# FFN input products: partial sums of the seven-product block scheme chained inside PSUM banks, with the combining and scaling steps rewritten to match

A Trainium2 kernel in Tile, reviewed for correctness before it was run.

## The reference

~~~python
import jax, jax.numpy as jnp
from jax import lax
import numpy as np
D_MODEL = 1024
BATCH = 1
SEQ = 1024
DEPTH = 2
N_MIXERS = 2
N_HGRN_LAYERS = (DEPTH + 1) // 2
N_ATTN_LAYERS = DEPTH // 2
HGRN_EXPAND = 128
HGRN_HEADS = D_MODEL // HGRN_EXPAND
HGRN_KEY_DIM = HGRN_EXPAND
HGRN_VAL_DIM = D_MODEL // HGRN_HEADS
HGRN_QK_WIDTH = HGRN_HEADS * HGRN_KEY_DIM
HGRN_V_WIDTH = HGRN_HEADS * HGRN_VAL_DIM
HGRN_IN_WIDTH = 2 * HGRN_QK_WIDTH + 2 * HGRN_V_WIDTH
HGRN_CHUNK = 64
ATTN_HEAD_DIM = 128
DILATED_GROUPS = ((128, 1), (512, 4), (2048, 16))
HEADS_PER_GROUP = 4
N_GROUPS = len(DILATED_GROUPS)
ATTN_HEADS = HEADS_PER_GROUP * N_GROUPS
ATTN_WIDTH = ATTN_HEADS * ATTN_HEAD_DIM
ROPE_THETA = 10000.0
D_FF = ((8 * D_MODEL // 3 + 255) // 256) * 256
NORM_EPS = 1e-6
kernel_name = "hgrn2_dilated_swa_interleaved_trunk"
def rmsnorm(x, gain):
    xf = x.astype(jnp.float32)
    y = xf * lax.rsqrt(jnp.mean(xf * xf, axis=-1, keepdims=True) + NORM_EPS)
    return (y * gain.astype(jnp.float32)).astype(x.dtype)
def rope_tables(seq_len):
    inv_freq = 1.0 / (ROPE_THETA ** (jnp.arange(0, ATTN_HEAD_DIM, 2, dtype=jnp.float32) / ATTN_HEAD_DIM))
    pos = jnp.arange(seq_len, dtype=jnp.float32)
    ang = pos[:, None] * inv_freq[None, :]
    return jnp.cos(ang)[:, None, :], jnp.sin(ang)[:, None, :]
def apply_rope(x, cos, sin):
    xf = x.astype(jnp.float32)
    x1, x2 = jnp.split(xf, 2, axis=-1)
    out = jnp.concatenate([x1 * cos - x2 * sin, x2 * cos + x1 * sin], axis=-1)
    return out.astype(x.dtype)
def hgrn2_mixer(u, w_in, lower_bound, out_gain, w_out):
    B, S, _ = u.shape
    H, K, V, C = HGRN_HEADS, HGRN_KEY_DIM, HGRN_VAL_DIM, HGRN_CHUNK
    proj = u @ w_in
    q, f, i, g = jnp.split(proj, [HGRN_QK_WIDTH, 2 * HGRN_QK_WIDTH, 2 * HGRN_QK_WIDTH + HGRN_V_WIDTH], axis=-1)
    lb = lower_bound.astype(jnp.float32)
    forget = lb + (1.0 - lb) * jax.nn.sigmoid(f.astype(jnp.float32))
    key = 1.0 - forget
    log_f = jnp.log(forget)
    query = jax.nn.silu(q.astype(jnp.float32))
    value = i.astype(jnp.float32)
    def to_chunks(t, d):
        return t.reshape(B, S // C, C, H, d).transpose(1, 0, 3, 2, 4)
    xs = (to_chunks(query, K), to_chunks(key, K), to_chunks(value, V), to_chunks(log_f, K))
    causal = jnp.tril(jnp.ones((C, C), dtype=bool))[:, :, None]
    def chunk_step(state, inp):
        qc, kc, vc, gc = inp
        b = jnp.cumsum(gc, axis=2)
        o_inter = jnp.einsum('bhck,bhkv->bhcv', qc * jnp.exp(b), state)
        diff = b[:, :, :, None, :] - b[:, :, None, :, :]
        decay = jnp.exp(jnp.where(causal, diff, -jnp.inf))
        scores = jnp.einsum('bhtk,bhsk,bhtsk->bhts', qc, kc, decay)
        o_intra = jnp.einsum('bhts,bhsv->bhtv', scores, vc)
        b_last = b[:, :, -1, :]
        k_to_end = kc * jnp.exp(b_last[:, :, None, :] - b)
        new_state = jnp.exp(b_last)[..., None] * state + jnp.einsum('bhck,bhcv->bhkv', k_to_end, vc)
        return new_state, o_inter + o_intra
    state0 = jnp.zeros((B, H, K, V), dtype=jnp.float32)
    _, o = lax.scan(chunk_step, state0, xs)
    o = o.transpose(1, 0, 3, 2, 4).reshape(B, S, H, V)
    o = rmsnorm(o, out_gain)
    o = o * jax.nn.silu(g.astype(jnp.float32)).reshape(B, S, H, V)
    return o.reshape(B, S, H * V).astype(u.dtype) @ w_out
def dilated_window_group(q, k, v, window, dilation):
    B, S, Hg, D = q.shape
    span = window // dilation
    L = S // dilation
    nb = -(-L // span)
    Lp = nb * span
    def to_blocks(t):
        t = t.reshape(B, L, dilation, Hg, D).transpose(0, 2, 3, 1, 4)
        t = jnp.pad(t, ((0, 0), (0, 0), (0, 0), (0, Lp - L), (0, 0)))
        return t.reshape(B, dilation, Hg, nb, span, D)
    qb, kb, vb = to_blocks(q), to_blocks(k), to_blocks(v)
    def with_prev(t):
        prev = jnp.pad(t, ((0, 0), (0, 0), (0, 0), (1, 0), (0, 0), (0, 0)))[:, :, :, :-1]
        return jnp.concatenate([prev, t], axis=4)
    kw, vw = with_prev(kb), with_prev(vb)
    scores = jnp.einsum('bdhnqe,bdhnke->bdhnqk', qb, kw, preferred_element_type=jnp.float32) * (D ** -0.5)
    blk = jnp.arange(nb)[:, None, None] * span
    qpos = blk + jnp.arange(span)[None, :, None]
    kpos = blk - span + jnp.arange(2 * span)[None, None, :]
    mask = (kpos <= qpos) & (kpos >= qpos - span) & (kpos >= 0)
    scores = jnp.where(mask, scores, -jnp.inf)
    m = jnp.max(scores, axis=-1, keepdims=True)
    p = jnp.exp(scores - m)
    l = jnp.sum(p, axis=-1, keepdims=True)
    out = jnp.einsum('bdhnqk,bdhnke->bdhnqe', p, vw.astype(jnp.float32)) / l
    lse = (m + jnp.log(l))[..., 0]
    out = out.reshape(B, dilation, Hg, Lp, D)[:, :, :, :L].transpose(0, 3, 1, 2, 4).reshape(B, S, Hg, D)
    lse = lse.reshape(B, dilation, Hg, Lp)[:, :, :, :L].transpose(0, 3, 1, 2).reshape(B, S, Hg)
    return out, lse
def dilated_attention_mixer(u, w_qkv, w_out, cos, sin):
    B, S, _ = u.shape
    qkv = (u @ w_qkv).reshape(B, S, 3, ATTN_HEADS, ATTN_HEAD_DIM)
    q = apply_rope(qkv[:, :, 0], cos, sin)
    k = apply_rope(qkv[:, :, 1], cos, sin)
    v = qkv[:, :, 2]
    outs, lses = [], []
    for gi, (window, dilation) in enumerate(DILATED_GROUPS):
        hs = slice(gi * HEADS_PER_GROUP, (gi + 1) * HEADS_PER_GROUP)
        o_g, lse_g = dilated_window_group(q[:, :, hs], k[:, :, hs], v[:, :, hs], window, dilation)
        outs.append(o_g)
        lses.append(lse_g)
    o = jnp.stack(outs, axis=2)
    lse = jnp.stack(lses, axis=2)
    alpha = jax.nn.softmax(lse, axis=2)
    o = (o * alpha[..., None]).reshape(B, S, ATTN_WIDTH).astype(u.dtype)
    return o @ w_out
def swiglu_ffn(u, w_in, w_down):
    gate, up = jnp.split(u @ w_in, 2, axis=-1)
    return (jax.nn.silu(gate) * up) @ w_down
def setup_inputs(seed: int = 0) -> dict:
    key = jax.random.key(seed)
    ks = jax.random.split(key, 13)
    f32 = jnp.float32
    def dense(k, shape, fan_in):
        return jax.random.normal(k, shape, f32) * (fan_in ** -0.5)
    def gain(k, shape):
        return 1.0 + 0.02 * jax.random.normal(k, shape, f32)
    return {
        "x": jax.random.normal(ks[0], (BATCH, SEQ, D_MODEL), f32),
        "norm_mix": gain(ks[1], (DEPTH, D_MODEL)),
        "norm_ffn": gain(ks[2], (DEPTH, D_MODEL)),
        "hgrn_w_in": dense(ks[3], (N_HGRN_LAYERS, D_MODEL, HGRN_IN_WIDTH), D_MODEL),
        "hgrn_lb_logits": 0.5 * jax.random.normal(ks[4], (DEPTH + 1, HGRN_QK_WIDTH), f32),
        "hgrn_out_norm": gain(ks[5], (N_HGRN_LAYERS, HGRN_VAL_DIM)),
        "hgrn_w_out": dense(ks[6], (N_HGRN_LAYERS, HGRN_V_WIDTH, D_MODEL), HGRN_V_WIDTH),
        "attn_w_qkv": dense(ks[7], (N_ATTN_LAYERS, D_MODEL, 3 * ATTN_WIDTH), D_MODEL),
        "attn_w_out": dense(ks[8], (N_ATTN_LAYERS, ATTN_WIDTH, D_MODEL), ATTN_WIDTH),
        "ffn_w_in": dense(ks[9], (DEPTH, D_MODEL, 2 * D_FF), D_MODEL),
        "ffn_w_down": dense(ks[10], (DEPTH, D_FF, D_MODEL), D_FF),
        "final_norm": gain(ks[11], (D_MODEL,)),
    }
def reference(x, norm_mix, norm_ffn, hgrn_w_in, hgrn_lb_logits, hgrn_out_norm, hgrn_w_out,
              attn_w_qkv, attn_w_out, ffn_w_in, ffn_w_down, final_norm):
    lb_table = jnp.cumsum(jax.nn.softmax(hgrn_lb_logits.astype(jnp.float32), axis=0), axis=0)
    cos, sin = rope_tables(x.shape[1])
    h = x
    for layer in range(DEPTH):
        u = rmsnorm(h, norm_mix[layer])
        if layer % N_MIXERS == 0:
            a = layer // N_MIXERS
            mix = hgrn2_mixer(u, hgrn_w_in[a], lb_table[layer], hgrn_out_norm[a], hgrn_w_out[a])
        else:
            a = layer // N_MIXERS
            mix = dilated_attention_mixer(u, attn_w_qkv[a], attn_w_out[a], cos, sin)
        h = h + mix
        h = h + swiglu_ffn(rmsnorm(h, norm_ffn[layer]), ffn_w_in[layer], ffn_w_down[layer])
    return rmsnorm(h, final_norm)
_drawn_inputs = setup_inputs
def setup_inputs(seed=0):
    import zlib
    import numpy as np
    out = dict(_drawn_inputs(seed))
    spreads = {}
    factors = {'norm_mix': 3.075, 'norm_ffn': 2.955, 'hgrn_out_norm': 3.924, 'final_norm': 2.826}
    for name, (base, spread) in spreads.items():
        noise = np.random.default_rng([zlib.crc32(name.encode()), seed]).standard_normal(out[name].shape)
        drawn = base * np.exp(spread * noise) if base else spread * noise
        out[name] = __import__('jax').numpy.asarray(drawn.astype(out[name].dtype))
    for name, factor in factors.items():
        out[name] = (out[name] * factor).astype(out[name].dtype)
    return out
~~~

## The kernel before

This version passed the check below.

~~~python
import math
from contextlib import ExitStack
import concourse.bass as bass
import concourse.tile as tile
from concourse import mybir
from concourse._compat import with_exitstack
F32 = mybir.dt.float32
F32R = mybir.dt.float32r
U8 = mybir.dt.uint8
AF = mybir.ActivationFunctionType
ALU = mybir.AluOpType
AX = mybir.AxisListType
P = 128
T = 1024
D = 1024
KT = D // P
H = 8
NH = 12
DFF = 2816
NF = DFF // P
FBLOCKS = (7, 8, 7)
FULL = ((0, 512), (512, 1024))
XCUTS = (FULL, ((0, 1024),))
KEEP = 2
LAST = (((0, 512),), ((512, 768),), ((768, 1024),))
STAGES = (1, 4, 16)
NMASK = 3 * len(STAGES) + 1
EPS = 1e-6
NEG = -1e38
SCALE = P ** -0.5
C_GAIN, C_FINAL, C_OUT, C_LB, C_N = 0, 32, 40, 41, 65
K_ID, K_BAND, K_DIAG, K_COS, K_SIN, K_LM = 0, 128, 384, 512, 1536, 2560
K_N = K_LM + NMASK * P
@with_exitstack
def trunk_kernel(ctx, tc, x, cols, consts, w_in, w_hout, w_qkv, w_aout, w_ffn, w_down, out):
    nc = tc.nc
    cp = ctx.enter_context(tc.tile_pool(name="cp", bufs=1))
    gp = ctx.enter_context(tc.tile_pool(name="gp", bufs=1))
    sp = ctx.enter_context(tc.tile_pool(name="sp", bufs=8))
    pmm = ctx.enter_context(tc.tile_pool(name="pmm", bufs=4, space=bass.MemoryType.PSUM))
    pax = ctx.enter_context(tc.tile_pool(name="pax", bufs=4, space=bass.MemoryType.PSUM))
    dp = ctx.enter_context(tc.tile_pool(name="dp", bufs=1, space=bass.MemoryType.DRAM))
    slots = {"wr": 2, "wx": 2, "wh": 3, "wl": 3, "ws": 4, "va": 16, "vb": 12, "vc": 8}
    def big(tag, name, dt=F32):
        return gp.tile([P, T], dt, tag=tag, name=name, bufs=slots[tag])
    def small(name, n):
        return sp.tile([P, n], F32, tag=f"s{n}", name=name, bufs=2 if n > 8 else 8)
    def mmps(name):
        return pmm.tile([P, 512], F32, tag="mm", name=name)
    def axps(name):
        return pax.tile([P, 512], F32, tag="ax", name=name)
    def hs(hh):
        return slice(hh * 512, hh * 512 + 512)
    def cs(c):
        return slice(c * P, c * P + P)
    def load_raw(src, n, name, tag="wr"):
        raw = big(tag, f"r_{name}")
        nc.sync.dma_start(raw[:, 0:n], src)
        return raw
    col = cp.tile([P, C_N], F32, name="col")
    xt = []
    early = {}
    for k in range(KT):
        t = big("vc", f"x{k}")
        if k == 0:
            nc.sync.dma_start(col[:], cols)
            early["f0"] = big("wr", "r_f0")
            nc.sync.dma_start(early["f0"][:, 0:256], w_in[H][:, 0:256])
        for a, b in XCUTS[k > 0]:
            nc.sync.dma_start(t[:, a:b], x[k][:, a:b])
        xt.append(t)
        if k == 0:
            nc.sync.dma_start(early["f0"][:, 256:D], w_in[H][:, 256:D])
        if k == 2:
            early["q0"] = load_raw(w_in[0], D, "q0")
    kon = cp.tile([P, K_COS], F32, name="kon")
    nc.sync.dma_start(kon[:], consts[:, 0:K_COS])
    ident = kon[:, K_ID:K_ID + P]
    band = kon[:, K_BAND:K_BAND + 2 * P]
    diag64 = kon[:, K_DIAG:K_DIAG + P]
    ones = cp.tile([P, P], F32, name="ones")
    nc.vector.memset(ones[:], 1.0)
    onesr = cp.tile([P, P], F32R, name="onesr")
    nc.vector.tensor_copy(onesr[:], ones[:])
    half = cp.tile([P, 8], F32, name="half")
    nc.vector.memset(half[:], -0.5)
    def split_w(src, n, name, cuts=()):
        hi = big("wh", f"h_{name}", F32R)
        lo = big("wl", f"l_{name}", F32R)
        for a, b in zip((0, *cuts), (*cuts, n)):
            nc.scalar.copy(hi[:, a:b], src[:, a:b])
            nc.vector.tensor_sub(lo[:, a:b], src[:, a:b], hi[:, a:b].bitcast(F32))
        return hi, lo
    def load_w(src, n, name, tag="wr"):
        raw = early.pop(name, None)
        if raw is None:
            raw = load_raw(src, n, name, tag)
        return split_w(raw[:, 0:n], n, name, (256,) if name == "f0" else ())
    def mm3(ps, whi, wlo, off, vs, first=True, last=True, cols=FULL):
        n = len(vs)
        for i, (vh, vl) in enumerate(vs):
            wh = whi[:, off + i * P:off + i * P + P]
            wl = wlo[:, off + i * P:off + i * P + P]
            for p, (a, b) in zip(ps, cols):
                nc.tensor.matmul(p[:, 0:b - a], wh, vh[:, a:b], start=(first and i == 0), stop=False)
                nc.tensor.matmul(p[:, 0:b - a], wh, vl[:, a:b], start=False, stop=False)
            for p, (a, b) in zip(ps, cols):
                nc.tensor.matmul(p[:, 0:b - a], wl, vh[:, a:b], start=False, stop=(last and i == n - 1))
    done_ps = {}
    def unit(src, vs, name):
        if name in done_ps:
            return done_ps.pop(name)
        whi, wlo = load_w(src, len(vs) * P, name)
        ps = [mmps(f"p_{name}_{hh}") for hh in range(2)]
        mm3(ps, whi, wlo, 0, vs)
        return ps
    def split(src, tag, name, scale=None, cuts=((0, T),)):
        hi = big(tag, f"{name}h", F32R)
        lo = big(tag, f"{name}l", F32R)
        for a, b in cuts:
            if scale is None:
                nc.scalar.copy(hi[:, a:b], src[:, a:b])
                nc.vector.tensor_sub(lo[:, a:b], src[:, a:b], hi[:, a:b].bitcast(F32))
            else:
                nc.scalar.activation(hi[:, a:b], src[:, a:b], AF.Copy, scale=scale)
                nc.vector.scalar_tensor_tensor(lo[:, a:b], src[:, a:b], scale, hi[:, a:b].bitcast(F32), ALU.mult, ALU.subtract)
        return hi, lo
    def rstd_cols(sumsq, n, width, name):
        ms = small(f"ms_{name}", 8)
        for o, s in sumsq:
            nc.vector.tensor_scalar(ms[:, o:o + s.shape[1]], s, 1.0 / width, EPS, ALU.mult, ALU.add)
        r = small(f"rs_{name}", 8)
        nc.gpsimd.tensor_tensor(r[:, 0:n], ms[:, 0:n], half[:, 0:n], op=ALU.pow)
        return r
    class Norm:
        def __init__(self, name, tag="ws"):
            self.name = name
            self.acc = big(tag, f"acc_{name}")
            self.begun = set()
        def add(self, h, k, lo=0, hi=T):
            for a in range(lo, hi, 512):
                b = min(a + 512, hi)
                first = a not in self.begun
                self.begun.add(a)
                if first:
                    nc.scalar.activation(self.acc[:, a:b], h[:, a:b], AF.Square)
                    continue
                sq = axps(f"sq_{self.name}{k}{a}")
                nc.scalar.activation(sq[:, 0:b - a], h[:, a:b], AF.Square)
                nc.vector.tensor_add(self.acc[:, a:b], self.acc[:, a:b], sq[:, 0:b - a])
        def sums(self, lo, hi):
            n = (hi - lo) // P
            ps = axps(f"nm_{self.name}{lo}")
            for c in range(n):
                nc.tensor.matmul(ps[:, cs(c)], self.acc[:, lo + c * P:lo + c * P + P], ones[:], start=True, stop=True)
            return ps[:, 0:n * P].rearrange("p (c n) -> p c n", c=n)[:, :, 0]
        def spread(self, r, o, n, key):
            ps = axps(f"rt_{self.name}{key}")
            for c in range(n):
                nc.tensor.transpose(ps[:, cs(c)], r[:, o + c:o + c + 1].to_broadcast([P, P]), ident)
            return ps
        def begin(self):
            self.r = rstd_cols([(4 * hh, self.sums(512 * hh, 512 * hh + 512)) for hh in range(2)], 8, D, self.name)
        def finish(self, tag):
            rb = big(tag, f"rb_{self.name}")
            for hh in range(2):
                nc.scalar.copy(rb[:, hs(hh)], self.spread(self.r, 4 * hh, 4, hh)[:])
            return rb
        def finish_part(self, lo, hi):
            r = rstd_cols([(0, self.sums(lo, hi))], (hi - lo) // P, D, f"{self.name}{lo}")
            return self.spread(r, 0, (hi - lo) // P, lo)
    def gain(i, k):
        return col[:, C_GAIN + i * 8 + k:C_GAIN + i * 8 + k + 1]
    v = [split(xt[k], "va", f"v0_{k}", gain(0, k), XCUTS[k > 0]) for k in range(KT)]
    for j, n in ((H, "f0"), (0, "q0")):
        done_ps[n] = unit(w_in[j], v, n)
    nm = Norm("n0")
    for k in range(KT):
        nm.add(xt[k], k)
    with tc.high_priority():
        nm.begin()
        rb = nm.finish("vb")
    lm = cp.tile([P, NMASK, 2, P], U8, name="lm")
    for i0 in range(0, NMASK, 8):
        n = min(8, NMASK - i0)
        lmf = big("ws", f"lmf{i0}")
        nc.sync.dma_start(lmf[:, 0:n * P], consts[:, K_LM + i0 * P:K_LM + (i0 + n) * P])
        for r in range(2):
            nc.vector.tensor_copy(lm[:, i0:i0 + n, r, :], lmf[:, 0:n * P].rearrange("p (i t) -> p i t", i=n))
    lg = col[:, C_LB:C_LB + 24]
    mx = small("lbm", 8)
    nc.vector.tensor_max(mx[:], lg[:, 0:8], lg[:, 8:16])
    nc.vector.tensor_max(mx[:], mx[:], lg[:, 16:24])
    ex = small("lbe", 24)
    for r in range(3):
        nc.vector.tensor_sub(ex[:, 8 * r:8 * r + 8], lg[:, 8 * r:8 * r + 8], mx[:])
    nc.scalar.activation(ex[:], ex[:], AF.Exp)
    den = small("lbd", 8)
    nc.vector.tensor_add(den[:], ex[:, 0:8], ex[:, 8:16])
    nc.vector.tensor_add(den[:], den[:], ex[:, 16:24])
    nc.vector.reciprocal(den[:], den[:])
    lb = cp.tile([P, 8], F32, name="lb")
    nc.vector.tensor_mul(lb[:], ex[:, 0:8], den[:])
    omlb = cp.tile([P, 8], F32, name="omlb")
    nc.vector.tensor_scalar(omlb[:], lb[:], -1.0, 1.0, ALU.mult, ALU.add)
    def scaled(ps, tag, name):
        t = big(tag, name)
        for hh in range(2):
            nc.vector.tensor_mul(t[:, hs(hh)], ps[hh][:], rb[:, hs(hh)])
        return t
    def gated(j, base, name):
        t = scaled(unit(w_in[base + j], v, f"{name}{j}"), "vc", f"{name}{j}")
        sg = big("wx", f"s{name}{j}")
        nc.scalar.activation(sg[:], t[:], AF.Sigmoid)
        nc.vector.tensor_mul(t[:], t[:], sg[:])
        return t
    def hgrn_fq(j):
        f = scaled(unit(w_in[H + j], v, f"f{j}"), "vc", f"f{j}")
        nc.scalar.activation(f[:], f[:], AF.Sigmoid)
        nc.vector.tensor_scalar(f[:], f[:], omlb[:, j:j + 1], lb[:, j:j + 1], ALU.mult, ALU.add)
        kk = big("vc", f"kk{j}")
        nc.vector.tensor_scalar(kk[:], f[:], -1.0, 1.0, ALU.mult, ALU.add)
        return f, kk, gated(j, 0, "q")
    def hgrn_ig(j):
        vt = scaled(unit(w_in[2 * H + j], v, f"i{j}"), "wx", f"i{j}")
        return vt, gated(j, 3 * H, "g")
    def column_sums(ps, src, hi, lo):
        nc.scalar.copy(hi, src)
        nc.vector.tensor_sub(lo, src, hi.bitcast(F32))
        nc.tensor.matmul(ps, onesr[:], hi, start=True, stop=False)
        nc.tensor.matmul(ps, onesr[:], lo, start=False, stop=True)
    def hgrn_scores(j, f, kk, q):
        at = big("ws", f"at{j}")
        qp = big("ws", f"qp{j}")
        tl = big("ws", f"tl{j}")
        for hh in range(2):
            h0 = hh * 512
            ps = axps(f"dg{j}{hh}")
            pr = big("vb", f"pr{j}{hh}", F32R)
            nc.gpsimd.tensor_mul(qp[:, hs(hh)], q[:, hs(hh)], kk[:, hs(hh)])
            column_sums(ps[:], qp[:, hs(hh)], pr[:, 0:512], pr[:, 512:T])
            nc.vector.tensor_mul(
                at[:, hs(hh)].rearrange("p (c t) -> p c t", c=4),
                ps.rearrange("p (c t) -> p c t", c=4),
                ident.unsqueeze(1).to_broadcast([P, 4, P]),
            )
            nc.vector.tensor_mul(qp[:, hs(hh)], q[:, hs(hh)], f[:, hs(hh)])
        def blocks(ap, n, m):
            return ap.rearrange("p (g b m) -> p g b m", b=n, m=m)
        space = iter([(tl, 0), (f, 0), (f, 256)])
        tot = f[:]
        for si, m in enumerate(STAGES):
            base, at0 = next(space)
            ng = T // (4 * m)
            tt_all = base[:, at0:at0 + 3 * ng].rearrange("p (g b) -> p g b", b=3)
            nxt = base[:, at0 + 3 * ng:at0 + 4 * ng]
            for hh in range(2):
                n2 = ng // 2
                gs = slice(hh * n2, hh * n2 + n2)
                mb = big("vb", f"mb{j}_{m}_{hh}")
                tv = tot.rearrange("p (g b) -> p g b", b=4)[:, gs, :]
                tt = tt_all[:, gs, :]
                qv = blocks(qp[:, hs(hh)], 4, m)
                kv = blocks(kk[:, hs(hh)], 4, m)
                mv = blocks(mb[:, 0:768], 6, m)
                nc.scalar.copy(mv[:, :, 0:3, :], qv[:, :, 1:4, :])
                nc.vector.tensor_mul(mv[:, :, 3:5, :], qv[:, :, 2:4, :], tv[:, :, 1:3].unsqueeze(3).to_broadcast([P, n2, 2, m]))
                nc.vector.tensor_mul(mv[:, :, 5, :], mv[:, :, 4, :], tv[:, :, 1:2].to_broadcast([P, n2, m]))
                pss = []
                if m == 1:
                    xp = big("vb", f"xp{j}_{hh}")
                    yh = big("vb", f"yh{j}_{hh}", F32R)
                    yl = big("vb", f"yl{j}_{hh}", F32R)
                    xv = blocks(xp[:, 0:768], 6, m)
                    for a, n in ((0, 3), (3, 2), (5, 1)):
                        nc.gpsimd.tensor_mul(xv[:, :, a:a + n, :], mv[:, :, a:a + n, :], kv[:, :, 0:n, :])
                for b in range(2):
                    ps = axps(f"lv{j}_{m}_{hh}_{b}")
                    pss.append(ps)
                    if m == 1:
                        sl = slice(b * 384, b * 384 + 384)
                        column_sums(ps[:, 0:384], xp[:, sl], yh[:, sl], yl[:, sl])
                        continue
                    for c in range(2):
                        c4 = 2 * b + c
                        nc.tensor.matmul(ps[:, c * 192:c * 192 + 192], kk[:, hh * 512 + c4 * P:hh * 512 + c4 * P + P], mb[:, c4 * 192:c4 * 192 + 192], start=True, stop=True)
                nc.vector.tensor_mul(tt[:, :, 1], tv[:, :, 2], tv[:, :, 3])
                nc.vector.tensor_mul(tt[:, :, 0], tv[:, :, 1], tt[:, :, 1])
                nc.vector.tensor_mul(nxt[:, gs], tv[:, :, 0], tt[:, :, 0])
                t0 = tv[:, :, 0:1].to_broadcast([P, n2, m])
                nc.vector.tensor_mul(qv[:, :, 1, :], qv[:, :, 1, :], t0)
                nc.vector.tensor_mul(qv[:, :, 2, :], mv[:, :, 3, :], t0)
                nc.vector.tensor_mul(qv[:, :, 3, :], mv[:, :, 5, :], t0)
                nc.vector.tensor_mul(kv[:, :, 0:2, :], kv[:, :, 0:2, :], tt[:, :, 0:2].unsqueeze(3).to_broadcast([P, n2, 2, m]))
                nc.vector.tensor_mul(kv[:, :, 2, :], kv[:, :, 2, :], tv[:, :, 3:4].to_broadcast([P, n2, m]))
                for b in range(2):
                    av = blocks(at[:, hh * 512 + b * 256:hh * 512 + b * 256 + 256], 4, m)
                    pv = blocks(pss[b][:, 0:384], 6, m)
                    for d, s0 in ((1, 0), (2, 3), (3, 5)):
                        mk = blocks(lm[:, 3 * si + d - 1].rearrange("p r t -> p (r t)"), 4, m)
                        nc.vector.copy_predicated(av[:, :, d:4, :], mk[:, :, d:4, :], pv[:, :, s0:s0 + 4 - d, :])
            tot = nxt
        tv = tot.rearrange("p (g b) -> p g b", b=2)
        nxt = f[:, 320:328]
        for hh in range(2):
            ps = axps(f"lw{j}_{hh}")
            for c in range(4):
                s = slice(hh * 512 + c * P, hh * 512 + c * P + P)
                nc.tensor.matmul(ps[:, cs(c)], kk[:, s], qp[:, s], start=True, stop=True)
            kv = blocks(kk[:, hs(hh)], 2, 64)
            qv = blocks(qp[:, hs(hh)], 2, 64)
            gs = slice(4 * hh, 4 * hh + 4)
            nc.vector.tensor_mul(kv[:, :, 0, :], kv[:, :, 0, :], tv[:, gs, 1:2].to_broadcast([P, 4, 64]))
            nc.vector.tensor_mul(qv[:, :, 1, :], qv[:, :, 1, :], tv[:, gs, 0:1].to_broadcast([P, 4, 64]))
            nc.vector.tensor_mul(nxt[:, gs], tv[:, gs, 0], tv[:, gs, 1])
            nc.vector.copy_predicated(
                at[:, hs(hh)].rearrange("p (c t) -> p c t", c=4),
                lm[:, NMASK - 1, 0].unsqueeze(1).to_broadcast([P, 4, P]),
                ps.rearrange("p (c t) -> p c t", c=4),
            )
        tot = nxt
        return kk, qp, at, tot
    def hgrn_state(j, kk, qp, at, tot, vt):
        vv = big("ws", f"vv{j}")
        for hh in range(2):
            ps = axps(f"vp{j}{hh}")
            for c in range(4):
                nc.tensor.transpose(ps[:, cs(c)], vt[:, hh * 512 + c * P:hh * 512 + c * P + P], ident)
            nc.scalar.copy(vv[:, hs(hh)], ps[:])
        kst = big("vb", f"kst{j}")
        sst = big("vb", f"sst{j}")
        for hh in range(2):
            ps = axps(f"kp{j}{hh}")
            n = 4 - hh
            for c in range(n):
                nc.tensor.transpose(ps[:, cs(c)], kk[:, hh * 512 + c * P:hh * 512 + c * P + P], ident)
            nc.scalar.copy(kst[:, hh * 512:hh * 512 + n * P], ps[:, 0:n * P])
        for hh in range(2):
            ps = axps(f"kv{j}{hh}")
            for c4 in range(4 - hh):
                c = hh * 4 + c4
                nc.tensor.matmul(ps[:, cs(c4)], kst[:, cs(c)], vv[:, cs(c)], start=True, stop=True)
                if c == 0:
                    nc.vector.tensor_copy(sst[:, cs(1)], ps[:, cs(0)])
                else:
                    nc.vector.scalar_tensor_tensor(sst[:, cs(c + 1)], sst[:, cs(c)], tot[:, c:c + 1], ps[:, cs(c4)], ALU.mult, ALU.add)
        on = big("ws", f"on{j}")
        for hh in range(2):
            ps = axps(f"op{j}{hh}")
            for c4 in range(4):
                c = hh * 4 + c4
                nc.tensor.matmul(ps[:, cs(c4)], at[:, cs(c)], vv[:, cs(c)], start=True, stop=(c == 0))
                if c:
                    nc.tensor.matmul(ps[:, cs(c4)], qp[:, cs(c)], sst[:, cs(c)], start=False, stop=True)
            oh = on[:, hs(hh)]
            nc.scalar.activation(oh, ps[:], AF.Square)
            ss = small(f"oss{j}{hh}", 4)
            nc.vector.reduce_sum(ss[:], oh.rearrange("p (c v) -> p c v", c=4), axis=AX.X)
            r = rstd_cols([(0, ss[:])], 4, P, f"o{j}{hh}")
            nc.vector.tensor_mul(
                oh.rearrange("p (c v) -> p c v", c=4),
                ps.rearrange("p (c v) -> p c v", c=4),
                r[:, 0:4].unsqueeze(2).to_broadcast([P, 4, P]),
            )
        return on
    def hgrn_tail(j, on, g):
        o = big("vb", f"o{j}")
        for hh in range(2):
            pt = axps(f"ot{j}{hh}")
            for c in range(4):
                nc.tensor.transpose(pt[:, cs(c)], on[:, hh * 512 + c * P:hh * 512 + c * P + P], ident)
            nc.vector.scalar_tensor_tensor(o[:, hs(hh)], pt[:], col[:, C_OUT:C_OUT + 1], g[:, hs(hh)], ALU.mult, ALU.mult)
        return o
    os_ = []
    pend = None
    for j in range(H):
        f, kk, q = hgrn_fq(j)
        if pend is not None:
            os_.append(hgrn_tail(*pend))
        if j == H - 1:
            vt = scaled(unit(w_in[2 * H + j], v, f"i{j}"), "wx", f"i{j}")
            sc = hgrn_scores(j, f, kk, q)
            g = gated(j, 3 * H, "g")
        else:
            vt, g = hgrn_ig(j)
            sc = hgrn_scores(j, f, kk, q)
        pend = (j, hgrn_state(j, *sc, vt), g)
    os_.append(hgrn_tail(*pend))
    ov = [split(os_[j], "va", f"ov{j}") for j in range(H)]
    hd = [dp.tile([KT, P, T], F32, name=f"hd{i}") for i in range(3)]
    OPS = ("b11", "b21", "t2", "t1", "t3", "b22", "t4")
    DORDER = [d for kk in range(4) for d in (kk, kk + 4)]
    def add_res(ps, h, k, nrm, spill, gi, name):
        for hh in range(2):
            nc.vector.tensor_add(h[:, hs(hh)], ps[hh][:], h[:, hs(hh)])
        hg = big("vc", f"{name}g{k}")
        nc.scalar.mul(hg[:], h[:], gain(gi, k))
        nrm.add(h, k)
        nc.sync.dma_start(spill[k], h[:])
        return hg
    def ffn_operands(kk, top, bot, tags, name):
        o = {n: big(tags[i], f"{name}{n}_{kk}", F32R) for i, n in enumerate(OPS)}
        def put(n, src):
            hi, lo = o[n][:, 0:512], o[n][:, 512:T]
            nc.scalar.copy(hi, src)
            nc.vector.tensor_sub(lo, src, hi.bitcast(F32))
        a = big("vc", f"{name}ta{kk}")
        b = big("vc", f"{name}tb{kk}")
        t1, t2, t3, t4 = a[:, 0:512], a[:, 512:T], b[:, 0:512], b[:, 512:T]
        put("b11", top[:, hs(0)])
        put("b21", bot[:, hs(0)])
        nc.vector.tensor_sub(t1, top[:, hs(1)], top[:, hs(0)])
        nc.vector.tensor_sub(t2, bot[:, hs(1)], t1)
        put("t2", t2)
        put("t1", t1)
        nc.gpsimd.tensor_sub(t3, bot[:, hs(1)], top[:, hs(1)])
        put("t3", t3)
        put("b22", bot[:, hs(1)])
        nc.gpsimd.tensor_sub(t4, bot[:, hs(0)], t2)
        put("t4", t4)
        return o
    def product(pool, w, off, ops, n, name):
        ps = pool(f"p{n}_{name}")
        whi, wlo = w
        for kk in range(4):
            wh = whi[:, off + kk * P:off + kk * P + P]
            wl = wlo[:, off + kk * P:off + kk * P + P]
            bh, bl = ops[kk][n][:, 0:512], ops[kk][n][:, 512:T]
            nc.tensor.matmul(ps[:], wh, bh, start=(kk == 0), stop=False)
            nc.tensor.matmul(ps[:], wh, bl, start=False, stop=False)
            nc.tensor.matmul(ps[:], wl, bh, start=False, stop=(kk == 3))
        return ps[:]
    w_head = {}
    def ffn_w_head(l, f):
        nm = f"{l}_{f}"
        ga = load_raw(w_ffn[l, f], D, f"fg{nm}")
        up = load_raw(w_ffn[l, NF + f], D, f"fu{nm}", "wx")
        wa = split_w(ga[:], T, f"fa{nm}")
        s12 = big("vb", f"s12{nm}")
        nc.vector.tensor_add(s12[:, 512:T], up[:, 0:512], up[:, 512:T])
        nc.vector.tensor_sub(s12[:, 0:512], s12[:, 512:T], ga[:, 0:512])
        w12 = split_w(s12[:], T, f"fb{nm}")
        return ga, up, s12, wa, w12
    def ffn_in(l, ops, nrm, act):
        for f in range(NF):
            nm = f"{l}_{f}"
            ga, up, s12, wa, w12 = w_head.pop(l) if f == 0 else ffn_w_head(l, f)
            s34 = big(("va", "vb")[l], f"s34{nm}")
            nc.vector.tensor_sub(s34[:, 0:512], ga[:, 0:512], up[:, 0:512])
            nc.vector.tensor_sub(s34[:, 512:T], ga[:, 512:T], s12[:, 0:512])
            w34 = split_w(s34[:], T, f"fc{nm}")
            w22 = split_w(up[:, 512:T], 512, f"fd{nm}")
            t = big("vc", f"t{nm}")
            z = big("vc", f"z{nm}")
            g = big("vc", f"g{nm}")
            u = big("vc", f"u{nm}")
            s1, u2, s5, u3 = t[:, 0:512], t[:, 512:T], z[:, 0:512], z[:, 512:T]
            nc.scalar.copy(s1, product(mmps, wa, 0, ops, "b11", nm))
            nc.vector.tensor_add(g[:, hs(0)], product(axps, wa, 512, ops, "b21", nm), s1)
            if f == 0:
                nrm.begin()
            nc.vector.tensor_add(u2, product(mmps, w12, 0, ops, "t2", nm), s1)
            nc.scalar.copy(s5, product(axps, w12, 512, ops, "t1", nm))
            nc.vector.tensor_add(s1, u2, s5)
            nc.vector.tensor_add(u3, product(mmps, w34, 0, ops, "t3", nm), u2)
            nc.vector.tensor_add(u[:, hs(1)], u3, s5)
            nc.vector.tensor_add(g[:, hs(1)], product(axps, w34, 512, ops, "b22", nm), s1)
            nc.vector.tensor_add(u[:, hs(0)], product(mmps, w22, 0, ops, "t4", nm), u3)
            if f == 0:
                rb = nrm.finish("vc")
            nc.vector.tensor_mul(g[:], g[:], rb[:])
            nc.scalar.activation(g[:], g[:], AF.Silu)
            nc.vector.tensor_mul(u[:], u[:], rb[:])
            nc.vector.tensor_mul(g[:], g[:], u[:])
            nc.sync.dma_start(act[f], g[:])
    def ffn_down(l, act, spill, done):
        h = []
        for d in range(KT):
            t = big("vc", f"h{l}_{d}")
            nc.sync.dma_start(t[:], spill[d])
            h.append(t)
        f0 = 0
        for bi, nf in enumerate(FBLOCKS):
            n = nf * P
            acts = []
            for i in range(nf):
                tags = ("va", "va") if bi == 1 else (("vb", "vb") if i < 6 else ("ws", "ws"))
                st = big("wx", f"st{l}_{f0 + i}")
                nc.sync.dma_start(st[:], act[f0 + i])
                acts.append(split(st, tags[0], f"ac{l}_{f0 + i}"))
            last = bi == len(FBLOCKS) - 1
            kept = {}
            for pi, part in enumerate(LAST if last and l == 1 else (FULL,)):
                seq = range(KT) if pi % 2 == 0 else range(KT - 1, -1, -1)
                for d in seq:
                    o = f0 * D + d * n
                    nm = f"fw{l}_{bi}_{d}_{part[0][0]}"
                    if d in kept:
                        whi, wlo = kept.pop(d)
                    else:
                        whi, wlo = load_w(w_down[l][:, o:o + n], n, nm, "wx" if last and d % 2 else "wr")
                    if d in seq[-KEEP:]:
                        kept[d] = whi, wlo
                    ps = [mmps(f"p{nm}_{i}") for i in range(len(part))]
                    mm3(ps, whi, wlo, 0, acts, cols=part)
                    for i, (a, b) in enumerate(part):
                        nc.vector.tensor_add(h[d][:, a:b], ps[i][:, 0:b - a], h[d][:, a:b])
                    if last:
                        done(h, d, part[0][0], part[-1][1], seq.index(d))
            f0 += nf
        return h
    op_tags = (
        ["vb"] * 10 + ["ws"] * 3 + ["va"] * 15,
        ["vb"] * 2 + ["ws"] * 3 + ["va"] * 16 + ["vb"] * 7,
    )
    def mixer_out(l, spill, load, vs, parts, name):
        nrm = Norm(name)
        h, ops = {}, {}
        def weights(d):
            n = len(vs) // parts * P
            return [load_w((w_hout, w_aout)[l][d][:, i * n:i * n + n], n, f"{name}w{d}_{i}") for i in range(parts)]
        for d in DORDER:
            t = big("vc", f"{name}h{d}")
            nc.sync.dma_start(t[:], load[d])
            ws = weights(d)
            if d == KT - 1:
                w_head[l] = ffn_w_head(l, 0)
            ps = [mmps(f"p_{name}{d}_{hh}") for hh in range(2)]
            m = len(vs) // parts
            for i, (whi, wlo) in enumerate(ws):
                mm3(ps, whi, wlo, 0, vs[i * m:i * m + m], first=(i == 0), last=(i == parts - 1))
            h[d] = add_res(ps, t, d, nrm, spill, 2 * l + 1, name)
            if d >= 4:
                ops[d - 4] = ffn_operands(d - 4, h[d - 4], h[d], op_tags[l][7 * (d - 4):7 * (d - 3)], name)
        return ops, nrm
    ops, nm = mixer_out(0, hd[0], x, ov, 1, "n1")
    act0 = dp.tile([NF, P, T], F32, name="act0")
    ffn_in(0, ops, nm, act0)
    nm = Norm("n2")
    v = [None] * KT
    def done0(h, d, lo, hi, i):
        nm.add(h[d], d)
        nc.sync.dma_start(hd[1][d], h[d][:])
        v[d] = split(h[d], "va", f"v2_{d}", gain(2, d))
    ffn_down(0, act0, hd[0], done0)
    nm.begin()
    done_ps["aq0"] = unit(w_qkv[0], v, "aq0")
    rb = nm.finish("vc")
    cb = big("vc", "cb")
    sb = big("vc", "sb")
    nc.sync.dma_start(cb[:], consts[:, K_COS:K_COS + T])
    nc.sync.dma_start(sb[:], consts[:, K_SIN:K_SIN + T])
    nc.vector.tensor_mul(cb[:], cb[:], rb[:])
    nc.vector.tensor_mul(sb[:], sb[:], rb[:])
    def tok(t, dil, hh):
        if dil == 1:
            return t[:, hs(hh)]
        n = 512 // dil
        return t.rearrange("p (r i) -> p i r", r=dil)[:, hh * n:hh * n + n, :]
    def nat(t, dil):
        return t if dil == 1 else t.rearrange("p (i r) -> p i r", r=dil)
    def rope(ps, dil, name):
        t = big("vc", name)
        bb = big("wx", f"{name}b")
        for hh in range(2):
            nc.vector.tensor_mul(bb[0:64, hs(hh)], ps[hh][64:128, :], sb[64:128, hs(hh)])
            nc.vector.tensor_mul(bb[64:128, hs(hh)], ps[hh][0:64, :], sb[0:64, hs(hh)])
            tv = tok(t, dil, hh)
            nc.vector.tensor_mul(tv, nat(ps[hh][:], dil), nat(cb[:, hs(hh)], dil))
            nc.vector.tensor_add(tv, tv, nat(bb[:, hs(hh)], dil))
        return t
    def attn_scores(j, gi, st):
        dil = (1, 4, 16)[gi]
        n = gi * 4 + j
        q = rope(unit(w_qkv[n], v, f"aq{n}"), dil, f"aq{n}")
        k = rope(unit(w_qkv[NH + n], v, f"ak{n}"), dil, f"ak{n}")
        blocks = []
        for b in range(8):
            if gi == 2 or (gi == 1 and b % 2 == 0) or b == 0:
                blocks.append((b, [b], diag64 if gi == 2 else band[:, P:2 * P]))
            else:
                blocks.append((b, [b - 1, b], band))
        order = sorted(blocks, key=lambda z: -len(z[1]))
        place = {}
        ptiles = []
        room = 0
        for b, ks, mask in order:
            if room < len(ks) * P:
                ptiles.append(big("ws", f"ap{n}_{len(ptiles)}"))
                room = T
            place[b] = ptiles[-1][:, T - room:T - room + len(ks) * P]
            room -= len(ks) * P
        ng = small(f"ng{n}", 8)
        cur = None
        for b, ks, mask in order:
            w = len(ks) * P
            if cur is None or cur[1] + w > 512:
                cur = [axps(f"as{n}_{b}"), 0]
            ps = cur[0][:, cur[1]:cur[1] + w]
            cur[1] += w
            nc.tensor.matmul(ps, q[:, cs(b)], k[:, ks[0] * P:ks[0] * P + w], start=True, stop=True)
            nc.vector.tensor_tensor_reduce(
                out=place[b], in0=ps, in1=mask, scale=1.0, scalar=-3e38, op0=ALU.add, op1=ALU.max,
                accum_out=st[:, gi, b, 0:1],
            )
        nc.vector.tensor_scalar_mul(ng[:], st[:, gi, :, 0], -SCALE)
        for b, ks, mask in order:
            nc.scalar.activation(place[b], place[b], AF.Exp, bias=ng[:, b:b + 1], scale=SCALE, accum_out=st[:, gi, b, 1:2])
        return blocks, place
    def attn_value(j, gi):
        dil = (1, 4, 16)[gi]
        n = gi * 4 + j
        pv = unit(w_qkv[2 * NH + n], v, f"av{n}")
        vt = big("wx", f"avt{n}")
        for hh in range(2):
            nc.vector.tensor_mul(tok(vt, dil, hh), nat(pv[hh][:], dil), nat(rb[:, hs(hh)], dil))
        vv = big("vc", f"avv{n}")
        for hh in range(2):
            ps = axps(f"avp{n}{hh}")
            for c in range(4):
                nc.tensor.transpose(ps[:, cs(c)], vt[:, hh * 512 + c * P:hh * 512 + c * P + P], ident)
            nc.scalar.copy(vv[:, hs(hh)], ps[:])
        return vv
    def attn_out(j, gi, vv, blocks, place):
        dil = (1, 4, 16)[gi]
        n = gi * 4 + j
        o = big("vb", f"ao{n}")
        pts = {}
        for hh in range(2):
            pairs = [(b, i, kc) for b in range(4 * hh, 4 * hh + 4) for i, kc in enumerate(blocks[b][1])]
            t = big("wx", f"apt{n}_{hh}")
            for g1 in range(0, len(pairs), 4):
                grp = pairs[g1:g1 + 4]
                ps = axps(f"apx{n}_{hh}_{g1}")
                for c, (b, i, kc) in enumerate(grp):
                    nc.tensor.transpose(ps[:, cs(c)], place[b][:, cs(i)], ident)
                    pts[(b, kc)] = t[:, cs(g1 + c)]
                nc.scalar.copy(t[:, g1 * P:(g1 + len(grp)) * P], ps[:, 0:len(grp) * P])
        for hh in range(2):
            ps = axps(f"apo{n}{hh}")
            for b in range(4 * hh, 4 * hh + 4):
                ks = blocks[b][1]
                for i, kc in enumerate(ks):
                    nc.tensor.matmul(ps[:, cs(b % 4)], vv[:, cs(kc)], pts[(b, kc)], start=(i == 0), stop=(i == len(ks) - 1))
            if dil == 1:
                nc.scalar.copy(o[:, hs(hh)], ps[:])
            else:
                r = dil // 2
                sl = slice(hh * r, hh * r + r)
                nc.scalar.copy(o.rearrange("p (i r) -> p r i", r=dil)[:, sl, :], ps.rearrange("p (r i) -> p r i", r=r))
        return o
    def attn_weights(j, st):
        dn = dp.tile([T, 3, 2], F32, name=f"dn{j}")
        nc.sync.dma_start(dn[:, 0, :].rearrange("(b p) s -> p b s", p=P), st[:, 0])
        for c in range(2):
            nc.sync.dma_start(
                dn[c * 512:c * 512 + 512, 1, :].rearrange("(p r) s -> p r s", r=4),
                st[:, 1].rearrange("p (r c) s -> p r c s", c=2)[:, :, c, :],
            )
        for r1 in range(2):
            nc.sync.dma_start(
                dn[:, 2, :].rearrange("(i c r) s -> i c r s", c=8, r=2)[:, :, r1, :],
                st[r1 * 64:r1 * 64 + 64, 2],
            )
        cm = small(f"cm{j}", 48)
        nc.sync.dma_start(cm[:], dn.rearrange("(p k) g s -> p (k g s)", k=8))
        cv = cm.rearrange("p (k g s) -> p g s k", g=3, s=2)
        mx = small(f"amx{j}", 8)
        nc.vector.tensor_max(mx[:], cv[:, 0, 0, :], cv[:, 1, 0, :])
        nc.vector.tensor_max(mx[:], mx[:], cv[:, 2, 0, :])
        e = small(f"ae{j}", 24)
        ev = e.rearrange("p (g k) -> p g k", g=3)
        nc.vector.tensor_sub(ev, cv[:, :, 0, :], mx.unsqueeze(1).to_broadcast([P, 3, 8]))
        nc.scalar.activation(e[:], e[:], AF.Exp, scale=SCALE)
        le = small(f"ale{j}", 24)
        lv = le.rearrange("p (g k) -> p g k", g=3)
        nc.vector.tensor_mul(lv, ev, cv[:, :, 1, :])
        den = small(f"ad{j}", 8)
        nc.vector.tensor_add(den[:], lv[:, 0, :], lv[:, 1, :])
        nc.vector.tensor_add(den[:], den[:], lv[:, 2, :])
        nc.vector.reciprocal(den[:], den[:])
        nc.vector.tensor_mul(ev, ev, den.unsqueeze(1).to_broadcast([P, 3, 8]))
        dw = dp.tile([3, T], F32, name=f"dw{j}")
        nc.sync.dma_start(dw.rearrange("g (p k) -> p g k", k=8), ev)
        return dw
    def attn_merge(j, dw, os3):
        for gi in range(3):
            wb = big("ws", f"wb{j}_{gi}")
            nc.sync.dma_start(wb[:], dw[gi].partition_broadcast(P))
            nc.vector.tensor_mul(os3[gi][:], os3[gi][:], wb[:])
    worder = []
    for j in range(4):
        st = sp.tile([P, 3, 8, 2], F32, tag="st", name=f"st{j}", bufs=2)
        os3 = []
        for gi in range(3):
            blocks, place = attn_scores(j, gi, st)
            if gi == 2:
                dw = attn_weights(j, st)
            vv = attn_value(j, gi)
            os3.append(attn_out(j, gi, vv, blocks, place))
        attn_merge(j, dw, os3)
        worder += os3
    ov = [split(o, "va" if i < 8 else "vb", f"aov{i}") for i, o in enumerate(worder)]
    ops, nm = mixer_out(1, hd[2], hd[1], ov, 2, "n3")
    act1 = dp.tile([NF, P, T], F32, name="act1")
    ffn_in(1, ops, nm, act1)
    nf_ = Norm("n4")
    ends, todo = [], []
    def emit(h, ps, k, lo, hi):
        y = big("va", f"y{k}_{lo}")
        for i in range(2):
            nc.vector.scalar_tensor_tensor(
                y[:, i * (hi - lo):(i + 1) * (hi - lo)], h[k + i][:, lo:hi],
                col[:, C_FINAL + k + i:C_FINAL + k + i + 1], ps[:, 0:hi - lo], ALU.mult, ALU.mult,
            )
        nc.sync.dma_start(
            out[k:k + 2, :, lo:hi].rearrange("k p t -> p k t"),
            y[:, 0:2 * (hi - lo)].rearrange("p (k t) -> p k t", k=2),
        )
    def done1(h, d, lo, hi, i):
        nf_.add(h[d], d, lo, hi)
        end = i == KT - 1
        if todo and i > 3:
            emit(*todo.pop(0))
        if end:
            ends.append((lo, hi))
        if ends and (hi == T if end else i == 3):
            a, b = ends.pop()
            ps = nf_.finish_part(a, b)
            todo.extend((h, ps, k, a, b) for k in range(0, KT, 2))
        while todo and end and hi == T:
            emit(*todo.pop(0))
    ffn_down(1, act1, hd[2], done1)
def _layout(inputs):
    import numpy as np
    f32 = np.float32
    a = {k: np.asarray(w) for k, w in inputs.items()}
    def units(w):
        kk, n = w.shape
        return w.reshape(kk // P, P, n // P, P).transpose(2, 1, 0, 3).reshape(n // P, P, kk)
    cols = np.zeros((P, C_N), f32)
    gains = [a["norm_mix"][0], a["norm_ffn"][0], a["norm_mix"][1], a["norm_ffn"][1], a["final_norm"]]
    for i, g in enumerate(gains):
        cols[:, i * 8:i * 8 + 8] = g.reshape(8, P).T
    cols[:, C_OUT] = a["hgrn_out_norm"][0]
    cols[:, C_LB:C_LB + 24] = a["hgrn_lb_logits"].reshape(3, 8, P).transpose(2, 0, 1).reshape(P, 24)
    i = np.arange(P)
    consts = np.zeros((P, K_N), f32)
    consts[:, K_ID:K_ID + P] = np.eye(P, dtype=f32)
    kr = np.arange(2 * P)[None, :]
    consts[:, K_BAND:K_BAND + 2 * P] = np.where((kr <= i[:, None] + P) & (kr >= i[:, None]), 0.0, NEG)
    consts[:, K_DIAG:K_DIAG + P] = np.where((i[:, None] // 64 == i[None, :] // 64) & (i[None, :] <= i[:, None]), 0.0, NEG)
    theta = (10000.0 ** (np.arange(0, P, 2) / P)).astype(f32)
    inv = f32(1.0) / theta
    ang = (np.arange(T, dtype=f32)[None, :] * inv[:, None]).astype(f32)
    cos, sin = np.cos(ang), np.sin(ang)
    consts[:, K_COS:K_COS + T] = np.concatenate([cos, cos])
    consts[:, K_SIN:K_SIN + T] = np.concatenate([sin, -sin])
    masks = []
    for m in STAGES:
        sb, tb = i[:, None] // m, i[None, :] // m
        masks += [(sb // 4 == tb // 4) & (sb == tb - d) for d in (1, 2, 3)]
    masks.append((i[:, None] < 64) & (i[None, :] >= 64))
    consts[:, K_LM:K_N] = np.concatenate(masks, axis=1)
    down = []
    for l in range(2):
        w = a["ffn_w_down"][l].reshape(NF, P, KT, P)
        parts, f0 = [], 0
        for nf in FBLOCKS:
            parts.append(w[f0:f0 + nf].transpose(1, 2, 0, 3).reshape(P, nf * D))
            f0 += nf
        down.append(np.concatenate(parts, axis=1))
    aout = a["attn_w_out"][0].reshape(3, 4, P, D).transpose(1, 0, 2, 3).reshape(NH * P, D)
    arrays = {
        "x": a["x"][0].T.reshape(KT, P, T),
        "cols": cols,
        "consts": consts,
        "w_in": units(a["hgrn_w_in"][0]),
        "w_hout": units(a["hgrn_w_out"][0]),
        "w_qkv": units(a["attn_w_qkv"][0]),
        "w_aout": units(aout),
        "w_ffn": np.stack([units(a["ffn_w_in"][l]) for l in range(2)]),
        "w_down": np.stack(down),
    }
    return {k: np.ascontiguousarray(w) for k, w in arrays.items()}
def kernel(**inputs):
    import numpy as _np
    import concourse.bacc as _bacc
    import concourse.tile as _tile
    from concourse import mybir as _mybir
    from concourse.bass_utils import run_bass_kernel_spmd as _run
    nc = _bacc.Bacc("TRN2", target_bir_lowering=False, num_devices=1)
    arrays, args = {}, []
    for name, a in _layout(inputs).items():
        arrays[f"in_{name}_dram"] = a
        args.append(nc.dram_tensor(f"in_{name}_dram", a.shape, _mybir.dt.from_np(a.dtype), kind="ExternalInput").ap())
    args.append(nc.dram_tensor("out_0_dram", (KT, P, T), _mybir.dt.float32, kind="ExternalOutput").ap())
    with _tile.TileContext(nc) as tc:
        trunk_kernel(tc, *args)
    r = _run(nc, [arrays], core_ids=[0])
    got = r.results[0]["out_0_dram"]
    return _np.ascontiguousarray(got.reshape(D, T).T).reshape(1, T, D)
~~~

## The change

The seven-product scheme of the FFN input layer combined its products with VectorE additions through SBUF scratch tiles. The new version lets TensorE do most of that adding. A bank is seeded with an earlier partial sum by a ScalarE copy, or keeps its own, and the next product accumulates on top with `start=False`. Two SBUF scratch tiles per feature block become one half-used tile, and several VectorE additions disappear.

~~~diff
--- before.py
+++ after.py
@@ -418,19 +418,35 @@
         put("b22", bot[:, hs(1)])
         nc.gpsimd.tensor_sub(t4, bot[:, hs(0)], t2)
         put("t4", t4)
         return o
-    def product(pool, w, off, ops, n, name):
-        ps = pool(f"p{n}_{name}")
+    def product(ps, w, off, ops, n, seeded=False):
         whi, wlo = w
         for kk in range(4):
             wh = whi[:, off + kk * P:off + kk * P + P]
             wl = wlo[:, off + kk * P:off + kk * P + P]
             bh, bl = ops[kk][n][:, 0:512], ops[kk][n][:, 512:T]
-            nc.tensor.matmul(ps[:], wh, bh, start=(kk == 0), stop=False)
-            nc.tensor.matmul(ps[:], wh, bl, start=False, stop=False)
-            nc.tensor.matmul(ps[:], wl, bh, start=False, stop=(kk == 3))
-        return ps[:]
+            nc.tensor.matmul(ps[:], wh, bh, start=(kk == 0 and not seeded), stop=False, skip_group_check=seeded)
+            nc.tensor.matmul(ps[:], wh, bl, start=False, stop=False, skip_group_check=seeded)
+            nc.tensor.matmul(ps[:], wl, bh, start=False, stop=(kk == 3), skip_group_check=seeded)
+    def quarters(wa, w12, w34, w22, ops, s5, hook, name):
+        p1, p5 = axps(f"p1_{name}"), axps(f"p5_{name}")
+        p2, p3 = mmps(f"p2_{name}"), mmps(f"p3_{name}")
+        product(p1, wa, 0, ops, "b11")
+        nc.scalar.copy(p2[:], p1[:])
+        product(p5, w12, 512, ops, "t1")
+        nc.scalar.copy(s5, p5[:])
+        hook()
+        product(p2, w12, 0, ops, "t2", True)
+        nc.scalar.copy(p3[:], p2[:])
+        product(p1, wa, 512, ops, "b21", True)
+        yield p1
+        product(p3, w34, 0, ops, "t3", True)
+        yield p3
+        product(p2, w34, 512, ops, "b22", True)
+        yield p2
+        product(p3, w22, 0, ops, "t4", True)
+        yield p3
     w_head = {}
     def ffn_w_head(l, f):
         nm = f"{l}_{f}"
         ga = load_raw(w_ffn[l, f], D, f"fg{nm}")
@@ -449,29 +465,25 @@
             nc.vector.tensor_sub(s34[:, 0:512], ga[:, 0:512], up[:, 0:512])
             nc.vector.tensor_sub(s34[:, 512:T], ga[:, 512:T], s12[:, 0:512])
             w34 = split_w(s34[:], T, f"fc{nm}")
             w22 = split_w(up[:, 512:T], 512, f"fd{nm}")
-            t = big("vc", f"t{nm}")
-            z = big("vc", f"z{nm}")
+            s5 = big("vc", f"s5{nm}")[:, 0:512]
             g = big("vc", f"g{nm}")
             u = big("vc", f"u{nm}")
-            s1, u2, s5, u3 = t[:, 0:512], t[:, 512:T], z[:, 0:512], z[:, 512:T]
-            nc.scalar.copy(s1, product(mmps, wa, 0, ops, "b11", nm))
-            nc.vector.tensor_add(g[:, hs(0)], product(axps, wa, 512, ops, "b21", nm), s1)
-            if f == 0:
-                nrm.begin()
-            nc.vector.tensor_add(u2, product(mmps, w12, 0, ops, "t2", nm), s1)
-            nc.scalar.copy(s5, product(axps, w12, 512, ops, "t1", nm))
-            nc.vector.tensor_add(s1, u2, s5)
-            nc.vector.tensor_add(u3, product(mmps, w34, 0, ops, "t3", nm), u2)
-            nc.vector.tensor_add(u[:, hs(1)], u3, s5)
-            nc.vector.tensor_add(g[:, hs(1)], product(axps, w34, 512, ops, "b22", nm), s1)
-            nc.vector.tensor_add(u[:, hs(0)], product(mmps, w22, 0, ops, "t4", nm), u3)
+            q = quarters(wa, w12, w34, w22, ops, s5, nrm.begin if f == 0 else lambda: None, nm)
+            c11 = next(q)
+            u3 = next(q)
+            nc.vector.tensor_add(u[:, hs(1)], u3[:], s5)
+            u4 = next(q)
+            nc.vector.tensor_add(g[:, hs(1)], u4[:], s5)
+            c21 = next(q)
             if f == 0:
                 rb = nrm.finish("vc")
-            nc.vector.tensor_mul(g[:], g[:], rb[:])
+            nc.vector.tensor_mul(g[:, hs(0)], c11[:], rb[:, hs(0)])
+            nc.vector.tensor_mul(g[:, hs(1)], g[:, hs(1)], rb[:, hs(1)])
             nc.scalar.activation(g[:], g[:], AF.Silu)
-            nc.vector.tensor_mul(u[:], u[:], rb[:])
+            nc.vector.tensor_mul(u[:, hs(0)], c21[:], rb[:, hs(0)])
+            nc.vector.tensor_mul(u[:, hs(1)], u[:, hs(1)], rb[:, hs(1)])
             nc.vector.tensor_mul(g[:], g[:], u[:])
             nc.sync.dma_start(act[f], g[:])
     def ffn_down(l, act, spill, done):
         h = []
~~~

## The check

The check is the build for the chip, then a run in the instruction-level simulator with its race detector on. The run must end, and the outputs must be finite and agree with the reference within bounds. The ways it can end:

A. it passes
B. a data race: two accesses to the same memory (SBUF, PSUM or DRAM) that nothing orders, a PSUM bank conflict among them
C. a semaphore race: a wait that different increments can meet, or an increment or clear that is not ordered with a wait and can change what the wait sees
D. deadlock or hang: instructions wait on each other for ever, whether the build finds the cycle, the simulator stops, or the run times out
E. NaN or inf turns up in an output or on the way
F. wrong values: finite, but they differ from the reference by more than the check allows
G. a read of memory that was never written or still holds another tile's data, or an access out of bounds
H. the build refuses the kernel: no space, an operand or instruction that the hardware rules do not allow, or a check of the builder such as low-precision accumulation
I. the chip stops the program with an error

## The review, before the run

**Written-bits under the seeded banks (the riskiest point).** `p2` and `p3` come from `pmm`. They receive `nc.scalar.copy(p2[:], p1[:])` and `nc.scalar.copy(p3[:], p2[:])`, and then only matmuls with `start=False`. The Trainium skill's "PSUM — Partial Sum Buffer" page says ScalarE writes leave the bits alone, and that such a matmul adds where a bit is set and overwrites where it is clear. Every bit of all four `mm` banks must therefore already be set.

- Earlier `mm` users are `unit`, `mixer_out` and `ffn_down`. Each group opens with a start matmul of 512 columns on 128 partitions, which sets every bit in the bank.
- The narrower `LAST` parts (256 columns) run only in `ffn_down(1, ...)`, after the last `ffn_in`.
- Inside `ffn_in` no matmul on `mm` has a start, so nothing clears the bits over the 22 trips.
- `p1` opens with `b11`, a real start, before `b21` adds onto it.

The seeds therefore survive. `skip_group_check=seeded` covers all 12 matmuls of each seeded product. The unseeded `b11` and `t1` open and close normal groups.

**Algebra.**
- `p1` = b11+b21, the old `g` half 0.
- `p2` = b11+t2 = u2, which is copied to `p3`.
- `p3` + t3 = u3, and `u` half 1 = u3+s5.
- `p2` + b22, plus s5, gives `g` half 1. The old code computed u2+s5+b22.
- `p3` + t4 gives `u` half 0.

Weight offsets match the old calls: wa 0/512, w12 0/512, w34 0/512, w22 0. The generator has four yields and four `next` calls. The read of u3 is emitted before `t4` goes into the same bank, because the addition stands between two `next` calls.

**Ordering.**
- `b21` after the copy reads `p1`, `b22` after the copy reads `p2`, and `t4` after VectorE reads `p3` are write-after-read pairs on one tile. Tile tracks them.
- Each seed copy before its matmuls is a write-after-write from ScalarE to TensorE, also tracked.
- No two engines meet in a bank without such an edge.

**PSUM slots.**
- `mm`: two tiles per trip, four slots.
- `ax`, trip 0: `p1`, `p5`, then the two `nm_` tiles from `nrm.begin`, which is exactly four. The two `rt_` tiles reuse the slots of `p5` and the `nm_` tiles. `p1` stays held until `rb` exists, and `rb` needs only those other slots.

**Weight slots (a doubtful place).** `wh` and `wl` have three slots, and each trip has four split pairs.
- `w22` is written in code before any product and needs a slot freed by the last product on `w12` (`t2`) or on `wa` (`b21`).
- Both products now wait for the ScalarE copy of `p1`, which stands later in code than the `w22` ScalarE copy. Strict code order on ScalarE would deadlock.
- Among instructions with no data dependency, Tile fixes order here only among first writes of one tag. The `p2` copy has its own tag and is ready after `b11`, so it goes first, `t2` runs, and `w22` gets its slot. The next trip's `wa`, `w12` and `w34` then follow `b21`, `b22` and `t4`. There is no cycle.

**SBUF.** `vc` needs `s5`, `u`, `g` per trip plus one `rb`, out of eight slots, which is fewer than before. Both halves of `g` and `u` are written before the Silu and the full-width multiply.

**Operand rules.** Every VectorE instruction has at most one PSUM input: `c11[:]` with `rb`, and `u3[:]` with `s5`. The same skill page allows ScalarE to read and write fp32 in PSUM. The seeds are full 512-column copies, so no stale byte of an earlier tile is read.

**Numerics.** Copies and accumulation remain fp32 and products remain F32R as before. Only the summation order changes.

Least trust: the seeded start-less groups on `p2` and `p3`, which lean on bits left by earlier tiles. The `w22` slot comes second.

Chances: A 0.84, B 0.01, C 0.01, D 0.04, E 0.01, F 0.05, G 0.01, H 0.03, I 0.00.

Forecast: A.

## The result

The version passed the check. It also gave the right result on a Trainium2 chip.

## An earlier try

An earlier version of this change deadlocked:

~~~text
DeadlockException: Deadlock detected!
Tile h0_7_8112 (needed by I-8113, InstDMACopy from kernel.py::492) is waiting for a slot of tag 'vc' of pool 'gp' (bufs=7); all of that tag's slots are held by h0_0_8098, h0_1_8100, h0_2_8102, h0_3_8104, h0_4_8106, h0_5_8108, h0_6_8110.
Tile r_fw0_2_7_0_9563 (needed by I-9564, InstDMACopy from kernel.py::58) is waiting for a slot of tag 'wx' of pool 'gp' (bufs=2); all of that tag's slots are held by r_fw0_2_3_0_9311, r_fw0_2_5_0_9437.
Tile pfw0_2_0_0_0_9132 (needed by I-9134, InstMatmult from kernel.py::105) is waiting for a slot of tag 'mm' of pool 'pmm' (bufs=4); all of that tag's slots are held by pfw0_0_7_0_0_8526, pfw0_0_7_0_1_8527, pfw0_1_7_0_0_9032, pfw0_1_7_0_1_9033.
Tile h_fw0_2_3_0_9313 (needed by I-9315, InstTensorCopy from kernel.py::91) is waiting for a slot of tag 'wh' of pool 'gp' (bufs=3); all of that tag's slots are held by h_fw0_2_0_0_9128, h_fw0_2_1_0_9187, h_fw0_2_2_0_9250.
Tile r_aq0_9641 (needed by I-9642, InstDMACopy from kernel.py::58) is waiting for a slot of tag 'wr' of pool 'gp' (bufs=2); all of that tag's slots are held by r_fw0_2_4_0_9374, r_fw0_2_6_0_9500.
[cut]
~~~

From that version to this one:

~~~diff
--- before.py
+++ after.py
@@ -40,7 +40,7 @@
     pmm = ctx.enter_context(tc.tile_pool(name="pmm", bufs=4, space=bass.MemoryType.PSUM))
     pax = ctx.enter_context(tc.tile_pool(name="pax", bufs=4, space=bass.MemoryType.PSUM))
     dp = ctx.enter_context(tc.tile_pool(name="dp", bufs=1, space=bass.MemoryType.DRAM))
-    slots = {"wr": 2, "wx": 2, "wh": 3, "wl": 3, "ws": 4, "va": 16, "vb": 12, "vc": 7}
+    slots = {"wr": 2, "wx": 2, "wh": 3, "wl": 3, "ws": 4, "va": 16, "vb": 12, "vc": 8}
     def big(tag, name, dt=F32):
         return gp.tile([P, T], dt, tag=tag, name=name, bufs=slots[tag])
     def small(name, n):
@@ -425,16 +425,16 @@
             wh = whi[:, off + kk * P:off + kk * P + P]
             wl = wlo[:, off + kk * P:off + kk * P + P]
             bh, bl = ops[kk][n][:, 0:512], ops[kk][n][:, 512:T]
-            nc.tensor.matmul(ps[:], wh, bh, start=(kk == 0 and not seeded), stop=False)
-            nc.tensor.matmul(ps[:], wh, bl, start=False, stop=False)
-            nc.tensor.matmul(ps[:], wl, bh, start=False, stop=(kk == 3))
+            nc.tensor.matmul(ps[:], wh, bh, start=(kk == 0 and not seeded), stop=False, skip_group_check=seeded)
+            nc.tensor.matmul(ps[:], wh, bl, start=False, stop=False, skip_group_check=seeded)
+            nc.tensor.matmul(ps[:], wl, bh, start=False, stop=(kk == 3), skip_group_check=seeded)
     def quarters(wa, w12, w34, w22, ops, s5, hook, name):
         p1, p5 = axps(f"p1_{name}"), axps(f"p5_{name}")
         p2, p3 = mmps(f"p2_{name}"), mmps(f"p3_{name}")
         product(p1, wa, 0, ops, "b11")
         nc.scalar.copy(p2[:], p1[:])
         product(p5, w12, 512, ops, "t1")
-        nc.scalar.copy(s5[:], p5[:])
+        nc.scalar.copy(s5, p5[:])
         hook()
         product(p2, w12, 0, ops, "t2", True)
         nc.scalar.copy(p3[:], p2[:])
@@ -466,15 +466,15 @@
             nc.vector.tensor_sub(s34[:, 512:T], ga[:, 512:T], s12[:, 0:512])
             w34 = split_w(s34[:], T, f"fc{nm}")
             w22 = split_w(up[:, 512:T], 512, f"fd{nm}")
-            s5 = gp.tile([P, 512], F32, tag="hf", name=f"s5{nm}", bufs=2)
+            s5 = big("vc", f"s5{nm}")[:, 0:512]
             g = big("vc", f"g{nm}")
             u = big("vc", f"u{nm}")
             q = quarters(wa, w12, w34, w22, ops, s5, nrm.begin if f == 0 else lambda: None, nm)
             c11 = next(q)
             u3 = next(q)
-            nc.vector.tensor_add(u[:, hs(1)], u3[:], s5[:])
+            nc.vector.tensor_add(u[:, hs(1)], u3[:], s5)
             u4 = next(q)
-            nc.vector.tensor_add(g[:, hs(1)], u4[:], s5[:])
+            nc.vector.tensor_add(g[:, hs(1)], u4[:], s5)
             c21 = next(q)
             if f == 0:
                 rb = nrm.finish("vc")
~~~

## Why

**Seeds in `p2` and `p3`.** The Trainium skill's page "PSUM — Partial Sum Buffer" says that a ScalarE write leaves the written-bits alone, and that a matmul without the start flag adds only where a bit is set. `nc.scalar.copy(p2[:], p1[:])` therefore survives only if the bank's bits were set earlier.

They were. Both tiles come from `mmps`. Every unseeded `mm` group before the last seed (`unit`, `mixer_out`, `ffn_down(0, ...)`) opens with a start over 512 columns and 128 partitions, which clears and then sets the whole bank. The 256-column groups of `LAST` run only in `ffn_down(1, ...)`, after the last seed.

Taking `p2` from `axps` would be a small slip (not run). `sums` issues four matmuls with `start=True` on 128 columns each, and each start clears the whole bank. Only columns 384 to 511 would keep set bits, so a seed landing next in that bank would be overwritten in columns 0 to 383. Right values over 22 trips in each of two layers show that the seeds held.

**Sums read between products.** `p3` holds t3 on top of u2, and later takes t4. The generator yields after t3, and `nc.vector.tensor_add(u[:, hs(1)], u3[:], s5)` is emitted before the `next` that leads to t4. Tile orders the two as a read followed by a write.

Draining the generator before the additions would make that read see u3 plus t4. That would give wrong values with no race (not run). The copy of `p2` into `p3` likewise stands before b22 enters `p2`.

**Weight slots.** `wh` has three slots and a trip makes four splits.
- The waiter is the `w22` split, which stands earlier in code than every product of its trip.
- The holders are `wa`, `w12` and `w34`, whose last readers stand later.
- `t2` must now wait for the ScalarE seed of `p2`, which also stands after the `w22` copy.

It resolves because the seed has another tag and may go ahead of the blocked copy. The earlier try supports this. It had the same order, and its deadlock message shows `wh` held by `h_fw0_2_0_0_9128` and its neighbours. First writes of a tag follow code order, so every `wh` tile of `ffn_in(0, ...)` had already had its slot.

**The `vc` slots.** This is the count that an earlier try decides. It had `"vc": 7` and kept `s5` in a tag of its own.

`ffn_down` loads `KT` = 8 tiles `h[d]` and keeps each until `done` in the last block.
- The waiter, `h0_7_8112`, is the eighth load.
- The holders, `h0_0` to `h0_6`, stand before it, but each is released only after its `done` call in the third block, which is later in code.
- The third block's first bank, `pfw0_2_0_0_0_9132`, waits for an `mm` slot.
- Those four slots belong to the d = 7 groups of the first two blocks, which drain through an addition into `h[7]`. That closes the cycle.

Eight slots remove it. Within `ffn_in`, `s5`, `g` and `u` plus `rb` make four, or seven with two trips in flight.

**The `ax` slots.** In the first trip `p1`, `p5` and the two `nm_` tiles fill four slots. `p5` leaves through the copy into `s5`, and the `nm_` tiles through `rstd_cols`. The `rt_` tiles can therefore start while `p1` still waits for `rb`.

**Not settled.** The earlier try also lacked `skip_group_check=seeded`, but it stopped at the deadlock. What the seeded matmuls would do without that flag is not shown. No timing is shown either.

## On a chip

A simulator pass leaves open what the written-bits hold on a real core, because the Trainium skill's PSUM page says they persist from earlier kernels; by the code, full-width start groups in `mm` come before the seeds. The chip run gave the right result, which supports this for that run; whether the change saves time rests on nothing shown.

## The review in hindsight

The forecast was right. The deciding step was the check that every earlier unseeded `mm` group opens with a start over the full bank, and that the narrow `LAST` groups come only after the last seed. The `w22` slot argument was also sound, and the earlier try's message bears it out for the first layer.

Two remarks were loose, though neither misled the forecast. "`vc` needs `s5`, `u`, `g` per trip plus one `rb`, out of eight slots" counts only `ffn_in`. The tight user of that tag is `ffn_down`, whose eight `h` tiles are all live at once, so there is no slot to spare. That function and the eight slots are the same as in the version before, which passed, so the conclusion held.

"Both halves of `g` and `u` are written before the Silu" is loose as well. `u` is finished after the Silu in code. This is harmless, since the Silu reads only `g`.

## What to carry to other kernels

When a PSUM bank is seeded by a copy and then accumulated into without a start, list every earlier matmul or transpose that can land in that bank. Check that they leave the bits set over the whole bank; a narrow start group clears more than it sets. When a change moves scratch tiles between tags, count each tag at its most crowded point in the whole kernel: here seven slots deadlocked in an untouched function that keeps eight tiles alive.
